# A change to a kernel

A Trainium2 kernel in Tile. Each change is traced through the code before it is run; then its result is given, and at the end why.

## The inputs

From the reference program:

~~~python
D_MODEL = 1024
BATCH = 1
SEQ = 1024
DEPTH = 1
GRID_W = 64
CTX_LEN = 256
D_MIX = D_MODEL
D_CONV = D_MIX // 2
CONV_HEADS = 8
CONV_HEAD_DIM = D_CONV // CONV_HEADS
D_CONV_H = (CONV_HEADS // 2) * CONV_HEAD_DIM
D_SSM = D_MIX - D_CONV
SSM_GROUP = 16
SSM_GROUPS = D_SSM // SSM_GROUP
SSM_STATE = 64
D_IN = 3 * D_CONV + D_SSM
D_FF = 2816
N_MOD = 9
EPS = 1e-6
DT_MIN = 1e-3
DT_MAX = 1e-1
kernel_name = "hymba_style_conv_s5_macaron_dit_block"
_drawn_inputs = setup_inputs
def setup_inputs(seed: int = 0) -> dict:
    key = jax.random.key(seed)
    ks = iter(jax.random.split(key, 40))
    f32 = jnp.float32
    def nrm(shape, scale):
        return scale * jax.random.normal(next(ks), shape, f32)
    def gain(shape):
        return 1.0 + nrm(shape, 0.05)
    L = DEPTH
    G, P, H = SSM_GROUPS, SSM_STATE, SSM_GROUP
    return {
        'x': nrm((BATCH, SEQ, D_MODEL), 1.0),
        'c': nrm((BATCH, D_MODEL), 1.0),
        'ctx': nrm((BATCH, CTX_LEN, D_MODEL), 1.0),
        'c_ctx': nrm((D_MODEL,), 1.0),
        'w_ada': nrm((L, D_MODEL, N_MOD * D_MODEL), 0.5 * D_MODEL ** -0.5),
        'b_ada': nrm((L, N_MOD * D_MODEL), 0.02),
        'ffn1_g_pre': gain((L, D_MODEL)),
        'ffn1_g_post': gain((L, D_MODEL)),
        'ffn1_w_gu': nrm((L, D_MODEL, 2 * D_FF), D_MODEL ** -0.5),
        'ffn1_w_down': nrm((L, D_FF, D_MODEL), D_FF ** -0.5),
        'mix_g_pre': gain((L, D_MODEL)),
        'mix_g_post': gain((L, D_MODEL)),
        'w_in': nrm((L, D_MODEL, D_IN), D_MODEL ** -0.5),
        'conv_w': nrm((L, 3, D_CONV), 3 ** -0.5),
        'ssm_lam_re': -0.5 + nrm((L, 2, G, P), 0.01),
        'ssm_lam_im': math.pi * jnp.arange(P, dtype=f32) + nrm((L, 2, G, P), 0.01),
        'ssm_log_dt': jax.random.uniform(next(ks), (L, 2, G), f32, math.log(DT_MIN), math.log(DT_MAX)),
        'ssm_b_re': nrm((L, 2, G, P, H), H ** -0.5),
        'ssm_b_im': nrm((L, 2, G, P, H), H ** -0.5),
        'ssm_c_re': nrm((L, 2, G, H, P), 0.5),
        'ssm_c_im': nrm((L, 2, G, H, P), 0.5),
        'ssm_d': nrm((L, D_SSM), 0.5),
        'w_glu': nrm((L, D_SSM, D_SSM), D_SSM ** -0.5),
        'b_glu': nrm((L, D_SSM), 0.02),
        'w_out': nrm((L, D_MIX, D_MODEL), D_MIX ** -0.5),
        'ffn2_g_pre': gain((L, D_MODEL)),
        'ffn2_g_post': gain((L, D_MODEL)),
        'ffn2_w_gu': nrm((L, D_MODEL, 2 * D_FF), D_MODEL ** -0.5),
        'ffn2_w_down': nrm((L, D_FF, D_MODEL), D_FF ** -0.5),
    }
def setup_inputs(seed=0):
    import zlib
    import numpy as np
    out = dict(_drawn_inputs(seed))
    spreads = {}
    factors = {'ctx': 173.64,
     'c_ctx': 41.032,
     'ffn1_g_pre': 4.784,
     'ffn1_g_post': 6.721,
     'mix_g_post': 3.53,
     'ssm_lam_re': 200.0,
     'b_glu': 55.137,
     'ffn2_g_pre': 5.712,
     'ffn2_g_post': 7.574,
     'w_glu': 2.683,
     'ssm_lam_im': 3.648,
     'ssm_log_dt': 4.189,
     'ssm_b_re': 4.015,
     'ssm_b_im': 3.853,
     'ssm_c_re': 4.018,
     'ssm_c_im': 4.025}
    for name, (base, spread) in spreads.items():
        noise = np.random.default_rng([zlib.crc32(name.encode()), seed]).standard_normal(out[name].shape)
        drawn = base * np.exp(spread * noise) if base else spread * noise
        out[name] = jnp.asarray(drawn.astype(out[name].dtype))
    for name, factor in factors.items():
        out[name] = (out[name] * factor).astype(out[name].dtype)
    return out
~~~

## The kernel

This version passes the check below. Parts that the changes do not touch are left out, as marked.

~~~python
import itertools
import math
from contextlib import ExitStack, nullcontext
import concourse.bass as bass
import concourse.tile as tile
from concourse import mybir
from concourse.masks import make_identity
F32 = mybir.dt.float32
F32R = mybir.dt.float32r
I32 = mybir.dt.int32
AF = mybir.ActivationFunctionType
OP = mybir.AluOpType
AX = mybir.AxisListType
P = 128
D = 1024
KT = D // P
DFF = 2816
NF = DFF // P
NT = 1024
NC = 256
EPS = 1e-6
G = 32
PAIRS = G // 2
H = 16
T8 = 8
CL = NT // T8
CC = NC // T8
PI = math.pi
BO, CO, EO, FO, TO = 0, 512, 1024, 1536, 1664
PW = 1920
class Lane:
    def __init__(self, tc, engine):
        self.tc = tc
        self.engine = engine
        self.on = False
        self.prev = None
    def __getattr__(self, name):
        f = getattr(self.engine, name)
        def call(*a, **kw):
            with self.tc.issue_after(self.prev) if self.on and self.prev else nullcontext():
                r = f(*a, **kw)
            self.prev = r.ins
            return r
        return call
class Lanes:
    def __init__(self, tc):
        nc = tc.nc
        for name in ("tensor", "vector", "scalar", "gpsimd", "sync"):
            setattr(self, name, Lane(tc, getattr(nc, name)))
    def order(self, on, *names):
        for name in names:
            getattr(self, name).on = on
class Kernel:
    def __init__(self, tc, es, ins, out):
        self.tc = tc
        self.nc = Lanes(tc)
        self.es = es
        self.i = ins
        self.out = out
        self.n = 0
        self.fill = None
        self.lag = 200
        self.lag2 = 1000
        self.pace = False
        self.floor = ()
    def nm(self, base):
        self.n += 1
        return f"{base}_{self.n}"
    def pool(self, name, bufs=1, **kw):
        return self.es.enter_context(self.tc.tile_pool(name=name, bufs=bufs, **kw))
    def t(self, pool, shape, tag, dt=F32, bufs=None):
        kw = {} if bufs is None else {"bufs": bufs}
        return pool.tile(shape, dt, tag=tag, name=self.nm(tag), **kw)
    def ring(self, tiles):
        self.tfree = list(tiles)
        self.tall = list(tiles)
    def ta(self):
        return self.tfree.pop(0)
    def td_(self, *tiles):
        self.tfree.extend(t for t in tiles if any(t is o for o in self.tall))
    def wr(self):
        w = self.wrs.pop(0)
        self.wrs.append(w)
        return w
    def z(self, shape=None, dt=F32):
        return self.t(self.zp, shape or [P, NT], "z", dt=dt)
    def t2(self, shape=None, dt=F32):
        return self.t(self.tp, shape or [P, 512], "t2", dt=dt, bufs=12)
    def wt(self, shape, dt=F32R):
        return self.t(self.wp, shape, "w", dt=dt)
    def ps(self):
        return self.psum.tile([P, 512], F32, tag="ps", name=self.nm("ps"))
# ... lines 93 to 109 left out
    def drain(self):
        while self.fill is not None:
            self.step()
    def load(self, dst, src):
        self.anchor = self.nc.sync.dma_start(dst, src).ins
    def paced(self, dst, src):
        with self.tc.issue_after(self.anchor):
            self.load(dst, src)
    def store(self, dst, src):
        self.nc.scalar.dma_start(dst, src)
    def tr(self, dst, src, n):
        self.nc.tensor.transpose(dst, src, self.ident[:n, :n])
    def split(self, hi, lo, src, e=None):
        self.nc.scalar.activation(hi, src, AF.Copy)
        self.last = (e or self.nc.vector).tensor_tensor(lo, src, hi.bitcast(F32), OP.subtract).ins
    def mul(self, o, a, b, e=None):
        (e or self.nc.vector).tensor_tensor(o, a, b, OP.mult)
    def add(self, o, a, b, e=None):
        (e or self.nc.vector).tensor_tensor(o, a, b, OP.add)
    def sub(self, o, a, b, e=None):
        (e or self.nc.vector).tensor_tensor(o, a, b, OP.subtract)
    def ts(self, o, a, s1, s2=None, op0=OP.mult, op1=OP.add):
        if s2 is None:
            self.nc.vector.tensor_scalar(o, a, s1, None, op0=op0)
        else:
            self.nc.vector.tensor_scalar(o, a, s1, s2, op0=op0, op1=op1)
    def stt(self, o, a, s, b, op0, op1):
        self.nc.vector.scalar_tensor_tensor(o, a, s, b, op0=op0, op1=op1)
    def setup(self):
        nc, i = self.nc, self.i
        self.cp = self.pool("cp")
        self.dr = self.pool("dr", space=bass.MemoryType.DRAM)
        self.psum = self.pool("psum", bufs=8, space=bass.MemoryType.PSUM)
        self.sm = self.pool("sm", bufs=8)
        self.wp = self.pool("wp", bufs=6)
        self.tp = self.pool("tp", bufs=1)
        self.tb = self.t(self.tp, [P, 5 * D], "tb")
        self.ring([self.tb[:, D * k : D * k + D] for k in range(5)])
        self.wrs = [self.t(self.wp, [P, D], f"wr{k}", bufs=1) for k in range(4)]
        self.zp = self.pool("zp", bufs=32)
        dr = self.dr
        self.x1d = self.t(dr, [T8, CL, D], "x1d")
        self.x2d = self.t(dr, [T8, CL, D], "x2d")
        self.rowd = [self.t(dr, [KT, P], f"rowd{k}") for k in range(4)]
        self.pd = self.t(dr, [PAIRS, P, TO], "pd")
        self.pwd = self.t(dr, [P, D], "pwd")
        self.brd = self.t(dr, [P, D], "brd")
        self.gd = self.t(dr, [H, G, 15, H], "gd")
        self.td = self.t(dr, [P, G, P], "td")
        self.ud = self.t(dr, [G * H, T8, CL], "ud")
        self.ucd = self.t(dr, [G * H, T8, CC], "ucd")
        self.yd = self.t(dr, [T8, H, G, CL], "yd")
        self.zd = [self.t(dr, [P, NT], f"zd{k}") for k in range(4)]
        self.t2d = [self.t(dr, [P, 512], f"t2d{k}") for k in range(NF // 2)]
        self.scd = [self.t(dr, [P, 4 * NC], f"scd{k}") for k in range(6)]
        self.sd = [[self.t(dr, [P, NT], f"sd{n}_{k}") for k in range(NF)] for n in range(2)]
        cp = self.cp
        rows = self.t2([16, P])
        self.load(rows[0:8, :], i["c"][0].rearrange("(k p) -> k p", p=P))
        self.load(rows[8:16, :], i["c_ctx"].rearrange("(k p) -> k p", p=P))
        self.ident = self.t(cp, [P, P], "ident")
        make_identity(self.tc.nc, self.ident)
        srow = self.t2([16, P])
        nc.scalar.activation(srow, rows, AF.Silu)
        pt = self.ps()
        self.tr(pt[:, :16], srow, 16)
        self.scol = self.t(cp, [P, 16], "scol")
        nc.vector.tensor_copy(self.scol, pt[:, :16])
        self.ones = self.t(cp, [P, 1], "ones")
        nc.gpsimd.memset(self.ones, 1.0)
        self.modc = {}
    def selector(self):
        nc, cp = self.nc, self.cp
        red = self.t(cp, [P, 32], "red")
        nc.vector.tensor_reduce(
            red, self.ident.rearrange("p (a j) -> p j a", j=32), axis=AX.X, op=OP.add
        )
        self.sel = self.t(cp, [P, P], "sel")
        for a in range(4):
            nc.vector.tensor_copy(self.sel[:, 32 * a : 32 * a + 32], red)
    def consts(self):
        nc, i, cp = self.nc, self.i, self.cp
        self.cols = self.t(cp, [P, 140], "cols")
        ra = self.t2([96, P])
        rb = self.t2([44, P])
        r = lambda a: a.rearrange("(k p) -> k p", p=P)
        self.load(ra[0:72, :], r(i["b_ada"][0]))
        yield
        for k, n in enumerate(("ffn1_g_pre", "mix_g_pre", "ffn2_g_pre")):
            self.load(ra[72 + 8 * k : 80 + 8 * k, :], r(i[n][0]))
            yield
        for k, n in enumerate(("ffn1_g_post", "mix_g_post", "ffn2_g_post")):
            self.load(rb[8 * k : 8 * k + 8, :], r(i[n][0]))
            yield
        self.load(rb[24:36, :], i["conv_w"][0].rearrange("w (k p) -> (w k) p", p=P))
        self.load(rb[36:40, :], r(i["ssm_d"][0]))
        self.load(rb[40:44, :], r(i["b_glu"][0]))
        yield
        pt = self.ps()
        self.tr(pt[:, :96], ra, 96)
        self.tr(pt[:, 96:140], rb, 44)
        nc.vector.tensor_copy(self.cols, pt[:, :140])
        cols = self.cols
        self.b_ada = lambda m: cols[:, 8 * m : 8 * m + 8]
        self.gpre = lambda k: cols[:, 72 + 8 * k : 80 + 8 * k]
        self.gpost = lambda k: cols[:, 96 + 8 * k : 104 + 8 * k]
        self.convw = lambda w, j: cols[:, 120 + 4 * w + j : 121 + 4 * w + j]
        self.ssmd = lambda j: cols[:, 132 + j : 133 + j]
        self.bglu = cols[:, 136:140]
        self.hbglu = self.t(cp, [P, 4], "hbglu")
        self.ts(self.hbglu, self.bglu, 0.5)
        yield
    def ada_load(self, mod, kt, w):
        self.load(w, self.i["w_ada"][0, kt * P : (kt + 1) * P, mod * D : (mod + 1) * D])
        return w
    def ada_acc(self, acc, w, kt, cond):
        s = self.scol[:, 8 * cond + kt : 8 * cond + kt + 1]
        if kt == 0:
            self.ts(acc, w, s)
        else:
            self.stt(acc, w, s, acc, OP.mult, OP.add)
    def ada_col(self, acc, mod, cond):
        nc = self.nc
        tmp = self.ta()
        nc.vector.transpose(tmp, acc)
        red = self.t(self.cp, [P, 32], f"red{mod}_{cond}")
        nc.vector.tensor_reduce(
            red, tmp.rearrange("p (b j) -> p b j", j=32), axis=AX.X, op=OP.add
        )
        self.td_(tmp)
        yield
        pt = self.ps()
        nc.tensor.matmul(pt[:, :32], self.sel, red, start=True, stop=True)
        col = self.t(self.cp, [P, KT], f"mod{mod}_{cond}")
        for q in range(4):
            r = slice(32 * q, 32 * q + 32)
            self.add(
                col[r, :],
# ... lines 248 to 252 left out
    def ada_scale(self, mod, cond, k):
        col = self.modc[mod, cond]
        self.stt(col, col, 1.0, self.gpre(k), OP.add, OP.mult)
    def ada_gate(self, mod, cond, k, half, slot):
        col = self.modc[mod, cond]
        self.stt(col, col, 0.5 if half else 1.0, self.gpost(k), OP.mult, OP.mult)
        yield
        pt = self.ps()
        self.tr(pt[:KT, :P], col, P)
        row = self.t2([KT, P])
        self.nc.vector.tensor_copy(row, pt[:KT, :P])
        self.load(self.rowd[slot][:, :], row)
        yield
    def gate_tile(self, slot):
        g = self.t(self.tp, [P, D], "gate", bufs=1)
        self.load(
            g, self.rowd[slot].rearrange("k p -> (k p)").partition_broadcast(P)
        )
        return g
# ... lines 272 to 293 left out
    def first_loads(self, side):
        self.mt = self.t(self.cp, [P, 2, KT], "mt")
        for mod in range(2):
            self.modc[mod, 0] = self.mt[:, mod, :]
# ... lines 298 to 310 left out
    def first_acc(self, mod, acc):
        for kt in range(KT):
            self.ada_acc(acc, self.ws[mod, kt // 2][:, kt % 2, :], kt, 0)
            yield
    def first_sum(self, mod, acc, pt):
        for k in range(4):
            c = 4 * mod + k
            self.nc.tensor.matmul(
                pt[:, c : c + 1], acc[:, k * P : (k + 1) * P], self.ones, start=True, stop=True
            )
    def first_cols(self, half, pt):
        sl = slice(4 * half, 4 * half + 4)
        b2 = self.cols[:, 0:16].rearrange("p (m k) -> p m k", m=2)
        self.add(self.mt[:, :, sl], pt[:, :8].rearrange("p (m k) -> p m k", m=2), b2[:, :, sl])
        self.stt(self.mt[:, 1, sl], self.mt[:, 1, sl], 1.0, self.gpre(0)[:, sl], OP.add, OP.mult)
    def rsq(self, ss):
        g = self.rsq_g(ss)
        while True:
            try:
                next(g)
            except StopIteration as e:
                return e.value
# ... lines 333 to 355 left out
    def square(self, ss, k, x):
        junk = self.t2([P, D], dt=mybir.dt.bfloat16)
        self.nc.scalar.activation(junk, x, AF.Square, accum_out=ss[:, k : k + 1])
    def squares(self, xs):
        ss = self.t(self.sm, [P, 4], "ss")
        for k, x in enumerate(xs):
            self.square(ss, k, x)
        return ss[:, : len(xs)]
    def prenorm(self, *a):
        for _ in self.prenorm_g(*a):
            pass
    def normer(self, xs, ss, a, b):
        self.scale(xs, self.rsq(ss))
        return self.blocks(xs, a, b)
    def scale(self, xs, r, e=None):
        for k, x in enumerate(xs):
            if e is None:
                self.ts(x, x, r[:, k : k + 1])
            else:
                e.activation(x, x, AF.Copy, scale=r[:, k : k + 1])
    def blocks(self, xs, a, b):
        nc = self.nc
        n = len(xs)
        def mm(kt):
            pt = self.ps()
            for k, xt in enumerate(xs):
                self.tr(pt[:, k * P : (k + 1) * P], xt[:, kt * P : (kt + 1) * P], P)
            return pt
        def one(kt, h, pt=None):
            pt = pt or mm(kt)
            nc.scalar.activation(
                h, pt[:, : n * P], AF.Identity, scale=a[:, kt : kt + 1], bias=b[:, kt : kt + 1]
            )
        return mm, one
# ... lines 390 to 411 left out
    def hop(self, x):
        o = self.z([P, 2, 512], dt=F32R)
        self.split(o[:, 0], o[:, 1], x)
        return o
# ... lines 416 to 462 left out
    def postnorm(self, *a):
        for _ in self.postnorm_g(*a):
            pass
    def load_block(self, dst, src):
        if isinstance(src, list):
            for k, s in enumerate(src):
                self.load(dst[32 * k : 32 * k + 32, :], s)
        else:
            self.load(dst, src)
    def wcols(self, w, c0, e=None):
        raw = self.wr().rearrange("p (k n) -> p k n", n=P)
        self.load(raw, w[:, c0 : c0 + P].rearrange("(k p) n -> p k n", p=P))
        hi, lo = self.wt([P, KT, P]), self.wt([P, KT, P])
        self.split(hi, lo, raw, e)
        return hi, lo
    def wrows(self, w, r0, alloc=None):
        raw = self.wr()
        self.load(raw, w[r0 : r0 + P, :])
        alloc = alloc or (lambda: self.wt([P, D]))
        hi, lo = alloc(), alloc()
        self.split(hi, lo, raw)
        return hi, lo
    def proj(self, pt, w, hi, lo, nk=KT):
        nc = self.nc
        for kt in range(nk):
            wh, wl = w[0][:, kt, :], w[1][:, kt, :]
            nc.tensor.matmul(pt, wh, hi(kt), start=kt == 0, stop=False)
            nc.tensor.matmul(pt, wh, lo(kt), start=False, stop=False)
            nc.tensor.matmul(pt, wl, hi(kt), start=False, stop=kt == nk - 1)
    def wop(self, x):
        o = self.wt([P, 2, 512])
        self.split(o[:, 0], o[:, 1], x)
        return o
    def g_lat(self, wgu, hb, sd, fills, early, late, held):
        nc = self.nc
        tmp, wops, bank, sums, out = {}, {}, {}, {}, {}
        A = {1: "g", 2: "g", 3: "gu", 4: "u", 5: "u", 6: "gu", 7: "gu"}
# ... lines 500 to 541 left out
        def fetch(n, most=len(loads)):
            while most and at[0] < len(loads) and (n is None or loads[at[0]][3] <= n) and loads[at[0]][2] < done:
                (f, side), q, _, _ = loads[at[0]]
                r = self.wrs[q].rearrange("p (k n) -> p k n", n=P)
                c0 = f * P + (DFF if side == "u" else 0)
                self.load(r, wgu[:, c0 : c0 + P].rearrange("(k p) n -> p k n", p=P))
                raws[f, side] = r
                at[0] += 1
                most -= 1
# ... lines 551 to 593 left out
            def new(c):
                tmp[f, c] = held[f][c] if c in held.get(f, ()) else self.t2()
                return tmp[f, c]
            def copy(c):
                nc.scalar.activation(new(c), pt, AF.Copy)
            def silu(t):
                nc.scalar.activation(t, t, AF.Silu)
# ... lines 601 to 639 left out
        left = {f: set(range(1, 8)) for f in range(NF)}
        look, done = 4, 0
        def prepare(n, eager=True):
            nonlocal done
            while done < min(n, len(seq)):
                fetch(done)
                prep(*seq[done])
                done += 1
                if eager:
                    fetch(None)
        def step(n):
            prod(*seq[n])
        count = itertools.count()
        def g_prod(look, limit):
            n = next(count)
            prepare(max(n + 1, min(n + look + 1, limit)), self.eager)
            step(n)
# ... lines 657 to 668 left out
    def s_fetch(self, sd, st, m, k):
        if m in (1, 2):
            j = k + NF // 2 * (m - 1)
            st[j] = self.z()
            self.paced(st[j][:, :512], sd[j][:, :512])
        if m == 2:
            for j in (k, NF // 2 + k):
                self.paced(st[j][:, 512:], sd[j][:, 512:])
    def d_lat(self, wd, sd, st, gate, xsrcs, dsts, ys, side=None, pre=None):
        nc = self.nc
        NH = NF // 2
# ... lines 680 to 727 left out
        def mm(k, tb, acc, a, b, fresh):
            on = dict(skip_group_check=not fresh)
            ah, al = a[:, 0, tb * P : tb * P + P], a[:, 1, tb * P : tb * P + P]
            nc.tensor.matmul(acc[tb], ah, b[:, 0], start=fresh and k == 0, stop=False, **on)
            nc.tensor.matmul(acc[tb], ah, b[:, 1], start=False, stop=False, **on)
            nc.tensor.matmul(acc[tb], al, b[:, 0], start=False, stop=k == NH - 1, **on)
# ... lines 734 to 737 left out
        def prep(n):
            while done[1] < min(len(seq), n + 4):
                self.s_fetch(sd, st, *seq[done[1]])
                done[1] += 1
            while done[0] < min(len(seq), n + 1):
                p = seq[done[0]]
                ops[p] = aop(*p), bop(*p)
                done[0] += 1
# ... lines 746 to 764 left out
        def square(q, t, x=None):
            junk = self.t2([P, 512], dt=mybir.dt.bfloat16)
            x = ys[t][:, 512 * q : 512 * q + 512] if x is None else x
            nc.scalar.activation(junk, x, AF.Square, accum_out=ss[:, q, t : t + 1])
        def gated(q, t, x=None):
            sl = slice(512 * q, 512 * q + 512)
            self.mul(ys[t][:, sl], ys[t][:, sl] if x is None else x, gate[:, sl])
        def final(t0, n):
            v = self.t(self.sm, [P, 4], "sv")[:, :n]
            self.add(v, ss[:, 0, t0 : t0 + n], ss[:, 1, t0 : t0 + n])
            r = self.rsq(v)
            yield
            for t in range(t0, t0 + n):
                self.stt(ys[t], ys[t], r[:, t - t0 : t - t0 + 1], xr[t], OP.mult, OP.add)
                self.td_(xr[t])
                self.store(dsts[t], ys[t])
                yield
        def first_half():
            for t in range(4):
                square(1, t)
                gated(1, t)
                if t % 2:
                    yield
            yield from final(0, 4)
            residual(4)
            if side is not None:
                yield from side
        xr = {}
        def residual(t0):
            for t in range(t0, t0 + 4):
                xr[t] = self.ta()
                self.load(xr[t], xsrcs[t])
# ... lines 797 to 835 left out
        def last(t):
            square(0, 4 + t, x[t])
            gated(0, 4 + t, x[t])
# ... lines 839 to 875 left out
        def prep(n):
            while len(ops) < min(n, NF):
                k = len(ops)
                w = self.wrows(wd, k * P)
                ss = self.t2([P, 2, NC], dt=F32R)
                self.split(ss[:, 0], ss[:, 1], sget(k))
                ops.append((w, ss))
# ... lines 883 to 915 left out
        p2 = A(x.shape[1])
# ... lines 917 to 934 left out
        self.nc.scalar.activation(k, r, AF.Sin, scale=0.5)
        self.stt(cm1, k, -2.0, k, OP.mult, OP.mult)
    def cmul(self, orr, oi, ar, ai, br, bi, t1, e=None):
        self.mul(orr, ar, br, e)
        self.mul(t1, ai, bi, e)
        self.sub(orr, orr, t1, e)
        self.mul(oi, ar, bi, e)
        self.mul(t1, ai, br, e)
        self.add(oi, oi, t1, e)
    def s5_params(self):
        nc, i = self.nc, self.i
        pl = nc.gpsimd
        arena, pv, ea, eb, ee = (self.ta() for _ in range(5))
        fw, bw = slice(0, 64), slice(64, 128)
        used = [0]
        def A(n):
            v = arena[:, used[0] : used[0] + n]
            used[0] += n
            assert used[0] <= D
            return v
# ... lines 955 to 1026 left out
        r8 = self.r8
# ... lines 1028 to 1090 left out
        for r in range(2):
            nc.scalar.activation(mag[bw], e32[r][bw, :, ::-1], AF.Copy)
            nc.scalar.activation(e32[r][bw], mag[bw], AF.Copy)
        yield
        for b in range(8):
            gs = slice(4 * b, 4 * b + 4)
            er, ei, xt = (
                u.rearrange("p (a m n) -> p a m n", a=4, m=4) for u in (ee[:, :512], ee[:, 512:], arena[:, :512])
            )
            shp = [P, 4, 4, 32]
            x0 = e32[0][:, gs, :].unsqueeze(2).to_broadcast(shp)
            x1 = e32[1][:, gs, :].unsqueeze(2).to_broadcast(shp)
            v0 = vv[:, 0, :, gs].rearrange("p m a -> p a m").unsqueeze(3).to_broadcast(shp)
            v1 = vv[:, 1, :, gs].rearrange("p m a -> p a m").unsqueeze(3).to_broadcast(shp)
            self.cmul(er, ei, x0, x1, v0, v1, xt, pl if b % 2 else None)
            for r, m in ((0, er), (1, ei)):
                c0 = EO + 256 * r
                self.load(
# ... lines 1109 to 1116 left out
        tab = ee.rearrange("p (w r t a) -> p w r t a", w=2, r=2, t=T8)
        nc.vector.tensor_copy(tab[fw, 0], pw[fw, :, 7::-1, :])
        nc.vector.tensor_copy(tab[bw, 0], pw[bw, :, 0:8, :])
        m = arena[:, 0:512].rearrange("p (r t a) -> p r t a", r=2, t=T8)
        nc.vector.tensor_copy(m[fw], pw[fw, :, 1:9, :])
        nc.vector.tensor_copy(m[bw], pw[bw, :, 8:0:-1, :])
        shp = [P, T8, 32]
        c8, s8 = (v[:, r, 0, :].unsqueeze(1).to_broadcast(shp) for r in range(2))
        mt = arena[:, 512:768].rearrange("p (t a) -> p t a", a=32)
        self.mul(tab[:, 1, 0], m[:, 0], c8)
# ... lines 1127 to 1129 left out
        self.mul(mt, m[:, 0], s8)
        self.sub(tab[:, 1, 1], tab[:, 1, 1], mt)
        self.load(self.pwd, ee)
        yield
        btmp = arena[:, 512:].rearrange("p (a h) -> p a h", h=H)
        qrb = qr.unsqueeze(2).to_broadcast([P, 32, H])
        qib = qi.unsqueeze(2).to_broadcast([P, 32, H])
        self.cmul(br_[:, 0], br_[:, 1], bb[:, 0], bb[:, 1], qrb, qib, btmp)
        self.load(self.brd, eb)
        self.td_(arena, pv, ea, eb, ee)
        yield
    def s5_prep(self):
        nc, i = self.nc, self.i
        pl = nc.gpsimd
        slot = lambda shape: self.t(self.zp, shape, "z")
        crs = [slot([P, 4, 2, 64]) for _ in range(2)]
# ... lines 1146 to 1154 left out
        for k in range(2):
            pl.memset(czp[k], 0.0)
        for _ in range(4):
            yield
        for k in range(2):
# ... lines 1160 to 1163 left out
            for d in range(2):
                r = slice(64 * d, 64 * d + 64)
                nc.scalar.activation(czp[k][r, :, d, :], ct[r, k], AF.Copy)
            yield
        kt_ = slot([P, G, 32])
        pdv = self.pd.rearrange("a p w -> p a w")
        shp = [P, 8, T8, H]
        def power(w, r, gs):
            return pw[:, w, r, :, gs].rearrange("p t a -> p a t").unsqueeze(3).to_broadcast(shp)
        for o in range(4):
            gs = slice(8 * o, 8 * o + 8)
            xr, xi, xt = slot(shp), slot(shp), slot(shp)
            b0 = br_[:, 0, gs, :].unsqueeze(2).to_broadcast(shp)
            b1 = br_[:, 1, gs, :].unsqueeze(2).to_broadcast(shp)
            self.cmul(xr, xi, power(0, 0, gs), power(0, 1, gs), b0, b1, xt, pl if o % 2 else None)
            yield
            pk = self.ps()
# ... lines 1181 to 1191 left out
            for r, xx in ((0, xr), (1, xi)):
                ev = slot([P, 8, P])
                for b in range(2):
# ... lines 1195 to 1201 left out
                    nc.scalar.activation(
                        ev[:, 4 * b : 4 * b + 4, :], pt.rearrange("p (a n) -> p a n", n=P), AF.Copy
                    )
                c0 = BO + 256 * r
# ... lines 1206 to 1212 left out
        for t in range(T8):
            r = slice(t * H, t * H + H)
            if t < 7:
                self.load(self.gd[:, :, 14 - t], kt_[r, :, 0:H])
# ... lines 1217 to 1220 left out
        for t in range(T8):
            r = slice(t * H, t * H + H)
            self.load(self.td[r], self.gd[:, :, 7 - t : 15 - t].rearrange("h g l k -> h g (l k)"))
            if t % TY == TY - 1:
                yield
        for o in range(4):
            gs = slice(8 * o, 8 * o + 8)
            mr, mi, xt = slot(shp), slot(shp), slot(shp)
            prb, pib = power(1, 0, gs), power(1, 1, gs)
            cr_ = ct[:, 0, gs, :].unsqueeze(2).to_broadcast(shp)
            ci_ = ct[:, 1, gs, :].unsqueeze(2).to_broadcast(shp)
            e = pl if o % 2 else None
            self.mul(mr, cr_, prb, e)
            self.mul(xt, ci_, pib, e)
# ... lines 1235 to 1237 left out
            self.mul(xt, cr_, pib, e)
            self.sub(mi, mi, xt, e)
            for r, m in ((0, mr), (1, mi)):
                c0 = CO + 256 * r
# ... lines 1242 to 1245 left out
    def u_ctx(self, hi, lo):
        for j in range(4):
            w = self.wcols(self.i["w_in"][0], 1536 + P * j)
            pt = self.ps()
            self.proj(pt[:, :NC], w, hi, lo)
            u = self.t2()[:, :NC]
            self.nc.scalar.activation(u, pt[:, :NC], AF.Copy)
            self.load(self.ucd[j * P : (j + 1) * P].rearrange("p t c -> p (t c)"), u)
    def u_lat(self, hi, lo, b, u):
        nc = self.nc
        win = self.i["w_in"][0]
        ws = [self.wcols(win, 1536 + P * (2 * b + j), nc.gpsimd if PU else None) for j in range(2)]
        us = [self.ta() for _ in range(2)]
        for h in range(2):
            cs = slice(512 * h, 512 * h + 512)
            for j in range(2):
                pt = self.ps()
                self.proj(pt, ws[j], lambda k: hi(k, h), lambda k: lo(k, h))
                self.nc.scalar.activation(us[j][:, cs], pt, AF.Copy)
                yield
        for j in range(2):
            m = 2 * b + j
            self.load(self.ud[m * P : m * P + P].rearrange("p t c -> p (t c)"), us[j])
        self.td_(*us)
        for m in (2 * b, 2 * b + 1):
            src = self.ud[m * P : m * P + P].rearrange("(g h) t c -> t h g c", h=H)
            for t in range(T8):
                self.load(u[t * H : t * H + H, 8 * m : 8 * m + 8, :CL], src[t])
        yield
    def s5_pair(self, a, u, yps):
        nc, pl = self.nc, self.nc.gpsimd
        fw, bw = slice(0, 64), slice(64, 128)
        pa, pb = self.z([P, EO]), self.z([P, EO])
        self.load(pa, self.pd[a, :, :EO])
        self.load(pb[:, : TO - EO], self.pd[a, :, EO:])
        self.load(
            pb[:, TO - EO : PW - EO].rearrange("p (q n) -> p q n", q=2), self.td[:, 2 * a : 2 * a + 2, :]
        )
        yield
        us = [u[:, 2 * a + q, :] for q in range(2)]
        bm = lambda q, r: pa[:, BO + 256 * r + P * q : BO + 256 * r + P * q + P]
        tab = lambda o, n: pb[:, o - EO : o - EO + 2 * n].rearrange("p (q c) -> p q c", q=2)
        bt = [self.ps()[:, : 2 * (CL + CC)].rearrange("p (r c) -> p r c", r=2) for _ in range(2)]
        for q in range(2):
            for r in range(2):
                nc.tensor.matmul(bt[q][:, r, :], bm(q, r), us[q], start=True, stop=True)
        hs = self.t2([P, 2, 2, 2, CC])
        shp = [P, 2, CC]
        for r in range(2):
            for q in range(2):
                self.mul(
                    hs[:, r, q], bt[q][:, :, CL:], tab(FO + 64 * r, CC)[:, q].unsqueeze(1).to_broadcast(shp)
                )
        self.sub(hs[:, 0, :, 0], hs[:, 0, :, 0], hs[:, 1, :, 1])
        self.add(hs[:, 0, :, 1], hs[:, 0, :, 1], hs[:, 1, :, 0])
        w = self.t2([P, 2, 2, CL])
        for r, c in ((fw, 0), (bw, CL - 1)):
            nc.vector.tensor_reduce(w[r, :, :, c : c + 1], hs[r, 0], axis=AX.X, op=OP.add)
        shp = [P, 2, 2, CL]
        er, ei = (tab(EO + 256 * r, CL) for r in range(2))
        p1, p2 = self.t2(shp), self.t2(shp)
        for q in range(2):
            for p, e in ((p1, er), (p2, ei)):
                self.mul(p[:, q], bt[q][:, :, :CL], e[:, q].unsqueeze(1).to_broadcast([P, 2, CL]))
        er, ei = (e.unsqueeze(2).to_broadcast(shp) for e in (er, ei))
        self.add(p1[:, :, 0], p1[:, :, 0], p2[:, :, 1])
        self.sub(p1[:, :, 1], p1[:, :, 1], p2[:, :, 0])
        n = CL - 1
        for q in range(2):
            for r in range(2):
                for d, z, o, c in ((fw, slice(0, n), slice(1, CL), 0), (bw, slice(n, 0, -1), slice(n - 1, None, -1), n)):
                    r8 = self.r8[d, 2 * a + q : 2 * a + q + 1].to_broadcast([64, n])
                    nc.vector.tensor_tensor_scan(
                        w[d, q, r, o], r8, p1[d, q, r, z], w[d, q, r, c : c + 1], op0=OP.mult, op1=OP.add
                    )
        q1 = self.t2(shp)
        self.mul(q1, w, er, pl)
        self.mul(w, w, ei, pl)
        self.sub(q1[:, :, 0], q1[:, :, 0], w[:, :, 1], pl)
        self.add(q1[:, :, 1], q1[:, :, 1], w[:, :, 0], pl)
        yield
        if not yps:
            yps.extend(self.ps() for _ in range(2))
        for q in range(2):
            o = yps[q][:, (a % 4) * CL : (a % 4) * CL + CL]
            t0 = TO - EO + P * q
            nc.tensor.matmul(o, pb[:, t0 : t0 + P], us[q][:, :CL], start=True, stop=False)
            for r in range(2):
                c0 = CO + 256 * r + P * q
                nc.tensor.matmul(o, pa[:, c0 : c0 + P], q1[:, q, r, :], start=False, stop=r == 1)
        yield
    def s5_out(self, j, yps, dst=None):
        nc = self.nc
        ye = self.z([P, 4, 2, CL])
        for q in range(2):
            nc.scalar.activation(ye[:, :, q, :], yps[q].rearrange("p (a c) -> p a c", c=CL), AF.Copy)
        ydf = self.yd.rearrange("t h g c -> (t h) g c")
        self.load(ydf[:, 8 * j : 8 * j + 8, :], ye.rearrange("p a q c -> p (a q) c"))
        y = self.ta() if dst is None else dst
        yv = y.rearrange("p (t c) -> p t c", t=T8)
        for g in range(8):
            self.load(yv[H * g : H * g + H], self.yd[:, :, 8 * j + g, :].rearrange("t h c -> h t c"))
        u = self.ta()
        self.load(u, self.ud[j * P : (j + 1) * P].rearrange("p t c -> p (t c)"))
        yield
        self.stt(y, u, self.ssmd(j), y, OP.mult, OP.add)
        nc.scalar.activation(u, y, AF.Square, scale=math.sqrt(0.044715))
        self.stt(u, u, 1.0, y, OP.add, OP.mult)
        nc.scalar.activation(u, u, AF.Tanh, scale=math.sqrt(2.0 / PI))
        self.stt(y, u, 1.0, y, OP.add, OP.mult)
        self.td_(u)
        if dst is None:
            self.load(self.zd[j], y)
            self.td_(y)
        yield
    def conv(self, hi, lo, yc):
        nc = self.nc
        win = self.i["w_in"][0]
        seq = [P * (4 * n + j) for j in range(4) for n in (1, 2, 0)]
        nxt = self.wcols(win, seq[0])
        for p, c0 in enumerate(seq):
            j, n = divmod(p, 3)
            w = nxt
            if n == 0:
                cv, o = self.z(), self.z()
                yc.append(o)
            for h in range(2):
                cs = slice(512 * h, 512 * h + 512)
                pt = self.ps()
                self.proj(pt, w, lambda k: hi(k, h), lambda k: lo(k, h))
                if h == 0 and p + 1 < len(seq):
                    nxt = self.wcols(win, seq[p + 1], nc.gpsimd if PC[p % len(PC)] else None)
                if n == 0:
                    nc.scalar.activation(cv[:, cs], pt, AF.Copy)
                else:
                    t = cv if n == 1 else o
                    if n == 2 and V0[j] or n == 1 and V1[j]:
                        h_ = self.t2()
                        nc.scalar.activation(h_, pt, AF.Copy)
                        self.mul(t[:, cs], t[:, cs], h_, nc.gpsimd)
                    else:
                        self.mul(t[:, cs], t[:, cs], pt)
# ... lines 1388 to 1390 left out
    def taps(self, j, cv, o):
        w0, w1, w2 = (self.convw(w, j) for w in range(3))
        self.nc.scalar.activation(o, cv, AF.Copy, scale=w1)
        if j < 2:
            self.stt(o[:, CL:], cv[:, : NT - CL], w0, o[:, CL:], OP.mult, OP.add)
            self.stt(o[:, : NT - CL], cv[:, CL:], w2, o[:, : NT - CL], OP.mult, OP.add)
            first = lambda v: v[:, 0:CL].rearrange("p (r k) -> p r k", k=8)
            last = lambda v: v[:, NT - CL : NT].rearrange("p (r k) -> p r k", k=8)
            self.stt(first(o)[:, :, 1:], last(cv)[:, :, :7], w0, first(o)[:, :, 1:], OP.mult, OP.add)
            self.stt(last(o)[:, :, :7], first(cv)[:, :, 1:], w2, last(o)[:, :, :7], OP.mult, OP.add)
        else:
            ov = o.rearrange("p (t c) -> p t c", t=T8)
            vv = cv.rearrange("p (t c) -> p t c", t=T8)
            self.stt(ov[:, :, 8:], vv[:, :, : CL - 8], w0, ov[:, :, 8:], OP.mult, OP.add)
            self.stt(ov[:, :, : CL - 8], vv[:, :, 8:], w2, ov[:, :, : CL - 8], OP.mult, OP.add)
    def out_conv(self, yc, part):
        nc = self.nc
        zr = lambda: self.z(dt=F32R)
        wo = [self.wrows(self.i["w_out"][0], k * P, zr) for k in range(4)]
        for t in range(T8):
# ... lines 1411 to 1426 left out
            part.append(self.z())
            nc.scalar.activation(part[t][:, :512], acc[0], AF.Copy)
            nc.vector.tensor_copy(part[t][:, 512:], acc[1])
            yield
# ... lines 1431 to 1447 left out
    def run(self):
        nc, i = self.nc, self.i
        self.nc.order(True, *G0)
        self.setup()
        self.r8 = self.t(self.cp, [P, 32], "r8")
        xs = i["x"][0].rearrange("(c t) d -> t c d", t=T8)
        os_ = self.out[0].rearrange("(c t) d -> t c d", t=T8)
# ... lines 1455 to 1473 left out
        def more_loads():
            yield from loads
            for k in range(4):
                self.load(xt2[k], xs[4 + k])
                yield
        more = more_loads()
        self.eager = False
        def eager():
            self.eager = True
# ... lines 1483 to 1491 left out
        while True:
# ... lines 1493 to 1495 left out
            except StopIteration as e:
                self.scale(xt, e.value, nc.scalar)
                break
        stages = [((0, 0), 1), ((0, 1), 2), ((1, 0), 5), ((1, 1), 3), (None, 7), (None, 6), (None, 4)]
# ... lines 1500 to 1512 left out
        def norm2():
            ss = self.t(self.sm, [P, 4], "ss")
            for k in range(4):
                self.square(ss, k, xt2[k])
                yield
            r = yield from self.rsq_g(ss)
            yield
            for k in range(4):
                self.scale(xt2[k : k + 1], r[:, k : k + 1], nc.scalar if k in X2A else None)
                yield
        def accs2():
            pt = self.ps()
            acc = tb[4].rearrange("p (m n) -> p m n", m=2)
            for kt in range(KT):
                self.ada_acc(acc, self.ws[kt], kt, 0)
                yield
            for mod in range(2):
                self.first_sum(mod, acc[:, mod, :], pt)
            yield
            self.first_cols(1, pt)
            yield
        q, a = norm2(), accs2()
        assert S1.index("h" * 5 if 0 else "h") >= 0
        hs = [k for k, c in enumerate(S1) if c == "h"]
        assert S1[: hs[5]].count("a") == 10 and S1[: hs[9]].count("q") == 17
        act.update(h=lambda: next(h), q=lambda: next(q), a=lambda: next(a))
# ... lines 1539 to 1545 left out
        def gates1():
            yield from self.ada_gate(2, 1, 0, True, 0)
            yield from self.ada_gate(2, 0, 0, True, 1)
        def scales4():
            self.ada_scale(4, 1, 1)
            self.ada_scale(4, 0, 1)
        def fill():
            for _ in range(FW):
                yield
            yield from self.ada_mods([
                (1, (1,), lambda: self.ada_scale(1, 1, 0)),
                (0, (1,), None),
                (2, (1, 0), gates1),
                (3, (1, 0), None),
                (4, (1, 0), scales4),
            ])
            yield from self.s5_params()
# ... lines 1563 to 1565 left out
        def side():
            ct = [self.z() for _ in range(2)]
            for b in range(2):
                self.load_block(ct[b], cblk(b))
            hc.extend(self.z([P, 4, NC], dt=F32R) for _ in range(4))
            yield from self.prenorm_g(ct, self.modc[1, 1], self.modc[0, 1], chi, clo, 3)
# ... lines 1572 to 1578 left out
        def prep():
            s5 = self.s5_prep()
            for _ in range(SF[0]):
                next(s5)
                yield
            for k in range(NF // 2):
                self.s_fetch(self.sd[0], st, 1, k)
                yield
                if k >= SF[1]:
                    next(s5, None)
            yield from s5
# ... lines 1590 to 1594 left out
        def fill56():
            for _ in range(DW):
                yield
            yield from self.ada_mods([
                (5, (0,), lambda: self.ada_gate(5, 0, 1, False, 2)),
                (6, (0,), None),
            ])
# ... lines 1602 to 1607 left out
        def mix_in(b, wait):
            hm.extend(self.z([P, 2, 512], dt=F32R) for _ in range(8))
            yield from self.prenorm_g(
                ys[4 * b : 4 * b + 4], self.modc[4, 0], self.modc[3, 0], lambda k: mhi(k, b), lambda k: mlo(k, b), wait
            )
# ... lines 1613 to 1620 left out
        def rest():
            yield from tail
            yield from mix_in(1, W1)
# ... lines 1624 to 1631 left out
        def ctx_in():
            yield from self.postnorm_g(yx, gate, [cblk(0), cblk(1)], None)
            yield from self.prenorm_g(yx, self.modc[4, 1], self.modc[3, 1], chi2, clo2, 1)
# ... lines 1635 to 1644 left out
        for t in range(T8):
            self.load(u[t * H : t * H + H, :, CL:], src[t])
        self.fill = self.ada_mods([(7, (0,), lambda: self.ada_scale(7, 0, 2))], 1)
        self.pace = False
# ... lines 1649 to 1689 left out
        def zsplit(h):
            zs = [self.z([P, 2, 512], dt=F32R) for _ in range(4)]
            for k in range(4):
                self.split(zs[k][:, 0], zs[k][:, 1], z[k][:, 512 * h : 512 * h + 512])
            return zs
        def glu(h, zs):
            sl = slice(512 * h, 512 * h + 512)
            for m in range(4):
                pt = self.ps()
                ms = slice(m * P, m * P + P)
                for k in range(4):
                    wh, wl = wg[k // 2][0][:, k % 2, ms], wg[k // 2][1][:, k % 2, ms]
# ... lines 1702 to 1704 left out
                th = self.t2()
                nc.scalar.activation(th, pt, AF.Tanh, scale=0.25, bias=self.hbglu[:, m : m + 1])
                self.stt(z[m][:, sl], th, 1.0, z[m][:, sl], OP.add, OP.mult)
        def ssplit(k, ss, sl):
            nc.scalar.activation(ss[:, 0], z[k][:, sl], AF.Copy, scale=0.25)
            self.stt(ss[:, 1], z[k][:, sl], 0.25, ss[:, 0].bitcast(F32), OP.mult, OP.subtract)
        for _ in range(UN2):
# ... lines 1712 to 1720 left out
        def spl(g):
            ss = [self.t2([P, 2, 256], dt=F32R) for _ in range(4)]
            for k in range(4):
                ssplit(k, ss[k], slice(256 * g, 256 * g + 256))
            return ss
        def evac(g, acc):
            for tb in range(2):
                for q in range(2):
                    sl = slice(512 * q, 512 * q + 512)
                    y = part[2 * g + tb]
                    self.add(y[:, sl], acc[tb][q], y[:, sl])
            tt = (2 * g, 2 * g + 1)
            return self.postnorm_g(
                part[2 * g : 2 * g + 2], gate, [self.x1d[t] for t in tt], [self.x2d[t] for t in tt]
            )
# ... lines 1736 to 1764 left out
        bl = [(mm, one), None]
        stages = [((0, 0), 1), ((0, 1), 2), ((1, 0), 5), ((1, 1), 3), (None, 7), (None, 6), (None, 4)]
        h = self.hops(stages, bl, hb)
        next(h)
        next(p)
        p = evac(3, acc)
        next(p)
        for _ in range(9):
            next(h)
        next(p)
        ssa = self.squares(part[4:])
        self.eager = True
        for _ in range(4):
            self.g_prod(4, 8)
        bl[1] = self.normer(part[4:], ssa, *ab)
        for _ in range(4):
            self.g_prod(4, 99)
        act = dict(h=lambda: next(h), p=lambda: self.g_prod(4, 99))
        for c in S2:
            act[c]()
        for _ in h:
            pass
        self.floor = (self.last,)
        st = {}
        def fill3():
            for _ in range(FW3):
                yield
            yield from self.ada_mods([(8, (0,), lambda: self.ada_gate(8, 0, 2, True, 3))])
        def side3():
            for k in range(4):
                self.s_fetch(self.sd[1], st, 1, k)
                yield
        self.fill = fill3()
        self.side = side3()
        for _ in ffn:
            pass
        self.drain()
        gate = self.gate_tile(3)
        for _ in self.d_lat(
            i["ffn2_w_down"][0], self.sd[1], st, gate, [self.x2d[t] for t in range(T8)], [os_[t] for t in range(T8)], []
        ):
            pass
PP = PH = PU = 0
PC = (0, 1, 0, 0, 1, 0, 1, 1, 0, 1, 1, 1)
FIVE = 4
S0 = 'lffllfllflllllll'
S1 = 'wahhaahaahafPpaaqwhafpahpwhwhhwqqqqqqqqqqqqpqqqqPeePhhhPhhhhehPhhpewwhhhPPPphPwhhehPh'
S2 = 'hhhhhhhhhhhhpphhppppphp'
X2A = (0, 2)
FW3 = 18
V0 = (1, 1, 0, 0)
V1 = (0, 0, 0, 0)
UNITS = (5, 0, 0, 2, 0, 0, 1, 1, 2, 0, 2, 1, 1, 0, 3, 1, 0, 0, 6)
EARLY = 4
A1 = 2
A2 = 0
E2 = 1
SF = (15, 1)
TY = 4
FC = 2
DW = 0
FW = 34
FN = 3
UN2 = 3
EARLY2 = 4
TAIL = 3
ENDS = (1, 1, 2)
DF = 1
SQ = 2
W0 = 1
W1 = 1
S6 = 1
G0 = ('vector',)
G1 = ()
TC_KW = dict(schedule_with_timeline_sim=True)
_INS = [
    "x", "c", "ctx", "c_ctx", "w_ada", "b_ada",
    "ffn1_g_pre", "ffn1_g_post", "ffn1_w_gu", "ffn1_w_down",
    "mix_g_pre", "mix_g_post", "w_in", "conv_w",
    "ssm_lam_re", "ssm_lam_im", "ssm_log_dt", "ssm_b_re", "ssm_b_im", "ssm_c_re", "ssm_c_im",
    "ssm_d", "w_glu", "b_glu", "w_out",
    "ffn2_g_pre", "ffn2_g_post", "ffn2_w_gu", "ffn2_w_down",
]
def body(tc, *args):
    ins = dict(zip(_INS, args))
    with ExitStack() as es:
        Kernel(tc, es, ins, args[len(_INS)]).run()
def kernel(**inputs):
    import numpy as np
    import concourse.bacc as bacc
    from concourse.bass_utils import run_bass_kernel_spmd
    nc = bacc.Bacc("TRN2", target_bir_lowering=False, num_devices=1, dynamic_dma_scratch_size=1024)
    arrays, args = {}, []
    for name in _INS:
        a = np.ascontiguousarray(inputs[name])
        arrays[f"in_{name}"] = a
        args.append(
            nc.dram_tensor(f"in_{name}", a.shape, mybir.dt.from_np(a.dtype), kind="ExternalInput").ap()
        )
    args.append(nc.dram_tensor("out_0", (1, NT, D), F32, kind="ExternalOutput").ap())
# ... lines 1865 to 1869 left out
~~~

## The check

Each version is built for the chip and then run in the instruction-level simulator with its race detector on. The run must end, and the outputs must be finite and agree with the reference within bounds. A version can fail by a data race, a semaphore race, a deadlock, NaN or inf, wrong values, a read of memory that it has not written, or a refusal by the build. The simulator fills memory that was never written with NaN and refuses most reads of bytes that still belong to an earlier tile. Tile gives a tile its slot at its first write; tiles of one tag take their slots in the order in which the code first writes them, while other ready work may be reordered; a deadlock over slots is found when the kernel is built.

## Change 1, to the kernel above

~~~diff
--- before.py
+++ after.py
@@ -178,6 +178,9 @@
         self.ones = self.t(cp, [P, 1], "ones")
         nc.gpsimd.memset(self.ones, 1.0)
         self.modc = {}
+        self.mask = self.t(cp, [P, 4 * CL + 5], "mask")
+        nc.gpsimd.memset(self.mask, 1.0)
+        nc.gpsimd.memset(self.mask[:, :: CL + 1], 0.0)
     def selector(self):
         nc, cp = self.nc, self.cp
         red = self.t(cp, [P, 32], "red")
@@ -1298,31 +1301,37 @@
                 )
         self.sub(hs[:, 0, :, 0], hs[:, 0, :, 0], hs[:, 1, :, 1])
         self.add(hs[:, 0, :, 1], hs[:, 0, :, 1], hs[:, 1, :, 0])
-        w = self.t2([P, 2, 2, CL])
-        for r, c in ((fw, 0), (bw, CL - 1)):
-            nc.vector.tensor_reduce(w[r, :, :, c : c + 1], hs[r, 0], axis=AX.X, op=OP.add)
+        n = CL + 1
+        pp, w, co = self.t2([P, SW]), self.t2([P, SW]), self.t2([P, SW])
+        for q in range(2):
+            nc.scalar.activation(
+                co[:, 2 * n * q : 2 * n * (q + 1) + q], self.mask[:, 2 * n * q : 2 * n * (q + 1) + q], AF.Copy,
+                scale=self.r8[:, 2 * a + q : 2 * a + q + 1],
+            )
+        seg = lambda v, c: v[:, c : c + 4 * n].rearrange("p (q r c) -> p q r c", q=2, r=2)
+        for d, c in ((fw, 0), (bw, n)):
+            nc.vector.tensor_reduce(seg(pp, 0 if c == 0 else 1)[d, :, :, c - (c > 0) : c + (c == 0)], hs[d, 0], axis=AX.X, op=OP.add)
         shp = [P, 2, 2, CL]
         er, ei = (tab(EO + 256 * r, CL) for r in range(2))
-        p1, p2 = self.t2(shp), self.t2(shp)
+        p1, p2 = seg(pp, 0)[:, :, :, 1:], self.t2(shp)
         for q in range(2):
             for p, e in ((p1, er), (p2, ei)):
                 self.mul(p[:, q], bt[q][:, :, :CL], e[:, q].unsqueeze(1).to_broadcast([P, 2, CL]))
         er, ei = (e.unsqueeze(2).to_broadcast(shp) for e in (er, ei))
         self.add(p1[:, :, 0], p1[:, :, 0], p2[:, :, 1])
         self.sub(p1[:, :, 1], p1[:, :, 1], p2[:, :, 0])
-        n = CL - 1
-        for q in range(2):
-            for r in range(2):
-                for d, z, o, c in ((fw, slice(0, n), slice(1, CL), 0), (bw, slice(n, 0, -1), slice(n - 1, None, -1), n)):
-                    r8 = self.r8[d, 2 * a + q : 2 * a + q + 1].to_broadcast([64, n])
-                    nc.vector.tensor_tensor_scan(
-                        w[d, q, r, o], r8, p1[d, q, r, z], w[d, q, r, c : c + 1], op0=OP.mult, op1=OP.add
-                    )
-        q1 = self.t2(shp)
-        self.mul(q1, w, er, pl)
-        self.mul(w, w, ei, pl)
-        self.sub(q1[:, :, 0], q1[:, :, 0], w[:, :, 1], pl)
-        self.add(q1[:, :, 1], q1[:, :, 1], w[:, :, 0], pl)
+        nc.vector.tensor_tensor_scan(
+            w[fw, 1 : 4 * n], co[fw, : 4 * n - 1], pp[fw, : 4 * n - 1], 0.0, op0=OP.mult, op1=OP.add
+        )
+        nc.vector.tensor_tensor_scan(
+            w[bw, 4 * n - 1 : 0 : -1], co[bw, 4 * n : 1 : -1], pp[bw, 4 * n : 1 : -1], 0.0, op0=OP.mult, op1=OP.add
+        )
+        w = seg(w, 1)[:, :, :, :CL]
+        q1, q2 = self.t2(shp), p2
+        self.mul(q1, w, er)
+        self.mul(q2, w, ei)
+        self.sub(q1[:, :, 0], q1[:, :, 0], q2[:, :, 1])
+        self.add(q1[:, :, 1], q1[:, :, 1], q2[:, :, 0])
         yield
         if not yps:
             yps.extend(self.ps() for _ in range(2))
@@ -1807,6 +1816,7 @@
 PP = PH = PU = 0
 PC = (0, 1, 0, 0, 1, 0, 1, 1, 0, 1, 1, 1)
 FIVE = 4
+SW = 520
 S0 = 'lffllfllflllllll'
 S1 = 'wahhaahaahafPpaaqwhafpahpwhwhhwqqqqqqqqqqqqpqqqqPeePhhhPhhhhehPhhpewwhhhPPPphPwhhehPh'
 S2 = 'hhhhhhhhhhhhpphhppppphp'
~~~

### Trace

1. Hunks in order.
- `setup`: new `mask` in `cp`, [P, 517] fp32, filled with 1.0, then zeroed at step 129 on GpSimd.
- `s5_pair`, tiles: `pp`, `w`, `co` of [P, 520] from tag `t2` (12 slots). `p1` becomes a view of `pp`. `hs`, `p2`, `q1` stay in `t2`.
- `s5_pair`, work: ScalarE writes `co`. Two reduces seed `pp`. Two long scans replace eight short ones. The four GpSimd operations move to VectorE, with `q2 = p2`.
- Constants: `SW = 520`. No PSUM bank or DRAM tile changes.

2. Mask and `co`. CL is 128, so n = 129 and 4n = 516. `self.mask[:, :: CL + 1]` zeroes 0, 129, 258, 387 and 516. For q = 0 the copy covers 0..257; for q = 1 it covers 258..516, because of the `+ q`. Every element of 0..516 is written. `self.r8` is allocated in `run` and filled by `s5_params` (partly left out). The old scans read the same columns, `2 * a + q`. A per-partition scale with Copy already appears in `scale`, and the Trainium skill's ScalarE page allows a [128,1] pointer scale. Closed.

3. Are all bytes of `pp` written before the scans? The forward seeds go to `seg(pp, 0)[fw, :, :, 0:1]`, which is 0, 129, 258, 387. With c = 129 the backward seeds go to `seg(pp, 1)[bw, :, :, 128:129]`, which is 129, 258, 387, 516. `p1` covers 129k+1 to 129k+128 on all partitions, for k = 0..3.
The forward scan reads 0..514 and the backward scan reads 516 down to 2. Each index is a seed or a `p1` element on its own half. The unwritten corners, 516 forward and 0 backward, lie outside both reads. No NaN enters.

4. Forward recurrence. Input 0 has coefficient 0, so `w[1]` is the seed. Input 1 gives `w[2] = r8 * seed + p1[0]`. Input 127 gives `w[128]` from `p1[126]`. Input 128 puts a discarded value in `w[129]`. Input 129 has coefficient 0 and its seed goes to `w[130]`, the first element of the next block. The last input, 514, writes `w[515]`. This is the removed loop's forward result.

5. Backward recurrence. The output `4 * n - 1 : 0 : -1` is 515..1, 515 elements. The inputs `4 * n : 1 : -1` are 516..2, also 515. Input 516 puts the seed in `w[515]`, element 127 of block 3. Input 515 gives element 126 from `p1[127]`, as the old `slice(n, 0, -1)` pairing did. Input 388 writes the discarded `w[387]`. Input 387 resets and seeds `w[386]`, element 127 of block 2. Input 2 writes `w[1]`.
`seg(w, 1)[:, :, :, :CL]` reads 1..128, 130..257, 259..386 and 388..515, all written. The gaps are not read. Values agree.

6. Can zero times the carried state give NaN? Only if the state is infinite or NaN. Each discarded value is one more step of the same recurrence, finite while its neighbours are. The initial value 0.0 is an immediate. Both scan tensors start at partition 0 or both at 64, so the quadrant hazard on the Trainium skill's VectorE page does not arise.

7. The products. `q1 = w * er` and `q2 = w * ei` replace the in-place form, with the same final add and subtract. `p2` was last read by the subtract into `p1`. Tile orders its reuse, and VectorE now holds both sides. The operands keep three free dimensions, and `cmul` already gives VectorE such shapes. The matmuls read `q1[:, q, r, :]` unchanged.

8. Slots of `t2`. The pair now holds hs, pp, w, co, p2 and q1: six tiles where it held five. Twelve slots allow two pairs. Nothing within one pair waits on a later pair's tile, so no printed cycle appears.

9. Space. Widening `t2` from 2048 to 2080 bytes adds 12 × 32 = 384. `mask` needs 2068, or 2080 padded. The large pools in bytes:
- `zp`: 32 × 4096 = 131072
- `wp`: (6 + 4) × 4096 = 40960
- `tp`: 20480 for `tb`, 24576 for the old `t2`, 4096 for `gate`

These make 221184.

10. `cp` on 32-byte padding: ident 512, scol 64, ones 32, cols 576, hbglu 32, mt 64, red 128, sel 512 and r8 128 make 2048. The printed `ada_mods` requests list twelve pairs of mod and condition. If each gets the printed `red` (128) and `mod` (32), that is 1920. So `cp` is 3968 and the old total without `sm` is 225152.

11. The limit. The Trainium skill's SBUF page gives 224 KiB per partition less the descriptor scratch. Read as bytes per partition, `dynamic_dma_scratch_size=1024` leaves 229376 − 1024 = 228352. The old kernel had 3200 left for `sm`. The new total without `sm` is 225152 + 2464 = 227616, leaving 736.

12. Does `sm` fit in 736? It has eight buffers per tag. The printed tags `ss` and `sv` take 8 × 32 = 256 each, 512 together, leaving 224. `d_lat` also indexes `ss[:, q, t : t + 1]` for two q and eight t, at least 64 bytes, allocated in a left-out line. `rsq_g` is partly left out; its result and any temporaries need homes too. One more eight-buffer tag costs 256 and exceeds 224; a 64-byte tile at eight buffers costs 512. Reuse of existing tiles in the left-out lines could avoid this, so the overflow is likely rather than certain.

13. Weighing. Values, initialisation and ordering close in steps 2 to 8; the riskiest access there is the reversed scan, closed by the zero at 516 and the backward seed at 516. The remaining fault is allocation, met at build before anything runs. The 2464 added bytes appear to use up the room that `sm` needs. A build refusal is the forecast, with a pass the alternative if the unseen `sm` tags are very few.

Verdict before the run: the build refuses it (chance of passing: 42 in 100).

### Result

The version was refused by the build.

~~~text
ValueError: Not enough space for pool "zp" with 128 kb per partition, max_allocated=0 in MemoryType.SB. There was 127.0625 kb per partition left
  Pool allocated at kernel.py:70
  line 1876, in kernel: body(tc, *args)
  line 1860, in body: with ExitStack() as es:
~~~

## Trying a fix

Steps 9 to 12 found this overflow: "zp" wants 128 kb and 127.0625 kb remain, 960 bytes short, against 2464 added. The 2080-byte `mask` repeats its 129-element period; 259 elements serve both copies in 1056 bytes, returning 1024.

~~~diff
--- before.py
+++ after.py
@@ -179,5 +179,5 @@
         nc.gpsimd.memset(self.ones, 1.0)
         self.modc = {}
-        self.mask = self.t(cp, [P, 4 * CL + 5], "mask")
+        self.mask = self.t(cp, [P, 2 * CL + 3], "mask")
         nc.gpsimd.memset(self.mask, 1.0)
         nc.gpsimd.memset(self.mask[:, :: CL + 1], 0.0)
@@ -1306,5 +1306,5 @@
         for q in range(2):
             nc.scalar.activation(
-                co[:, 2 * n * q : 2 * n * (q + 1) + q], self.mask[:, 2 * n * q : 2 * n * (q + 1) + q], AF.Copy,
+                co[:, 2 * n * q : 2 * n * (q + 1) + q], self.mask[:, : 2 * n + q], AF.Copy,
                 scale=self.r8[:, 2 * a + q : 2 * a + q + 1],
             )
~~~

The memset now zeroes 0, 129 and 258. The copies read 258 and 259 elements, so `co` keeps its zeros at 0, 129, 258, 387 and 516. The saving of 1024 bytes covers the missing 960 with 64 to spare. Remaining risks are a pool allocated after "zp" in left-out lines, or a slot deadlock from six `t2` tiles per pair; the values traced in steps 2 to 7 stay the same, so a pass is likely. Chance of passing: 85 in 100.

The patched version passed the check.

The pass confirms that the shorter `mask` fits and that the outputs stay within bounds, with neither feared risk appearing; the patched version was not run on a chip. The patch cures the fault for the check and gives up no part of the change. The hunks were not run apart. The 64 bytes to spare are arithmetic, not a printed figure.

## Why change 1 failed

The rule is the build's: all SBUF pools share one partition's space, and the pool that no longer fits is named even when the growth lies in others. `zp` is the last SBUF pool that `setup` opens, and the change adds no buffer to it. Before the change 2464 − 960 = 1504 bytes were spare: room for the 384 bytes of the wider `t2`, but not for the 2080 of this `mask`, even alone.

On a chip. The build refuses this version, so no program exists and nothing reaches a chip.

The trace in hindsight. Steps 9 to 12 decided it: the 2464 bytes of growth hold, set against a limit taken as 228352. Step 12 rested on left-out lines, namely `rsq_g` and the allocation of `ss` in `d_lat`, and step 10 assumed the printed sizes of `red` and `mod` for every request. The result settles that doubt: on the trace's limit and sums, `sm` and whatever else they leave out come to 736 + 960 = 1696 bytes; how they divide is not printed. The patched version keeps the scan ranges, seeds and tile use of steps 3 to 8, and it passed.

To carry over. When a change adds a constant tile or widens a tag with many slots in a nearly full SBUF, add the padded bytes times the buffers and compare them with the spare room, and ask whether a repeating table needs more than one period.
